# A change to a kernel

A Trainium2 kernel in raw Bass for eight cores. Each change is traced through the code before it is run; then its result is given, and at the end why.

## The inputs

From the reference program:

~~~python
D_MODEL = 1024
BATCH = 8
SEQ = 2048
DEPTH = 2
RET_HEADS = 4
RET_DK = D_MODEL // RET_HEADS
RET_DV = 2 * RET_DK
RET_CHUNK = 128
ROPE_BASE = 10000.0
HGRN_HEADS = 8
HGRN_DK = D_MODEL // HGRN_HEADS
HGRN_DV = D_MODEL // HGRN_HEADS
HGRN_CHUNK = 64
LB_FLOOR = 1e-30
FNET_GROUPS = 4
FNET_WIDTH = D_MODEL
FNET_GROUP_DIM = FNET_WIDTH // FNET_GROUPS
D_FF = 2816
CONV_W = 3
N_BRANCH = 3
EPS = 1e-6
RET_QK_W = RET_HEADS * RET_DK
RET_V_W = RET_HEADS * RET_DV
HGRN_K_W = HGRN_HEADS * HGRN_DK
HGRN_V_W = HGRN_HEADS * HGRN_DV
D_IN = 2 * RET_QK_W + 2 * RET_V_W + 3 * HGRN_K_W + 2 * HGRN_V_W + FNET_WIDTH + N_BRANCH * D_MODEL
def setup_inputs(seed: int = 0) -> dict:
    key = jax.random.key(seed)
    ks = jax.random.split(key, 14)
    f32 = jnp.float32
    def nrm(k, shape, fan_in):
        return jax.random.normal(k, shape, f32) * (fan_in ** -0.5)
    x = jax.random.normal(ks[0], (BATCH, SEQ, D_MODEL), f32)
    positions = jnp.tile(jnp.arange(SEQ, dtype=jnp.int32)[None, :], (BATCH, 1))
    norm_w = 1.0 + 0.05 * jax.random.normal(ks[1], (DEPTH, 4, D_MODEL), f32)
    w_in = nrm(ks[2], (DEPTH, D_MODEL, D_IN), D_MODEL)
    hgrn_lb_logits = jax.random.normal(ks[3], (2, DEPTH, HGRN_K_W), f32)
    hgrn_norm_w = 1.0 + 0.05 * jax.random.normal(ks[4], (DEPTH, HGRN_DV), f32)
    w_ret_o = nrm(ks[5], (DEPTH, RET_V_W, D_MODEL), RET_V_W)
    w_hgrn_o = nrm(ks[6], (DEPTH, HGRN_V_W, D_MODEL), HGRN_V_W)
    w_fnet = nrm(ks[7], (DEPTH, FNET_WIDTH, D_MODEL), FNET_WIDTH)
    w_out = nrm(ks[8], (DEPTH, D_MODEL, D_MODEL), D_MODEL)
    w_up = nrm(ks[9], (DEPTH, D_MODEL, 2 * D_FF), D_MODEL)
    conv_w = nrm(ks[10], (DEPTH, CONV_W, 2 * D_FF), CONV_W)
    conv_b = 0.01 * jax.random.normal(ks[11], (DEPTH, 2 * D_FF), f32)
    w_down = nrm(ks[12], (DEPTH, D_FF, D_MODEL), D_FF)
    return {"x": x, "positions": positions, "norm_w": norm_w, "w_in": w_in,
            "hgrn_lb_logits": hgrn_lb_logits, "hgrn_norm_w": hgrn_norm_w,
            "w_ret_o": w_ret_o, "w_hgrn_o": w_hgrn_o, "w_fnet": w_fnet, "w_out": w_out,
            "w_up": w_up, "conv_w": conv_w, "conv_b": conv_b, "w_down": w_down}
~~~

## The kernel

This version passes the check below. Parts that the changes do not touch are left out, as marked.

~~~python
import contextlib
import numpy as np
import concourse.bass as bass
import concourse.mybir as mybir
from concourse.bass_utils import run_bass_kernel_spmd
F32 = mybir.dt.float32
BF16 = mybir.dt.bfloat16
I32 = mybir.dt.int32
AF = mybir.ActivationFunctionType
ALU = mybir.AluOpType
D = 1024
S = 2048
DEPTH = 2
DFF = 2816
DIN = 15360
NT = 16
NG = 4
EPSV = 1e-6
C_RQ, C_RK, C_RV, C_RG, C_HQ, C_HZF, C_HZB, C_HI, C_HG, C_FU, C_GA = 0, 1024, 2048, 4096, 6144, 7168, 8192, 9216, 10240, 11264, 12288
# ... lines 20 to 26 left out
NPRM = 388
# ... lines 28 to 30 left out
class Steps:
    def __init__(self, sem, known, names):
        self.sem, self.known, self.names, self.n = sem, known, names, 0
    def step(self, *name):
        self.n += 1
        self.names[name] = self.n
        return self.sem, 1
    def here(self, *name):
        self.names[name] = self.n
    def after(self, *name):
        return self.sem, (self.known[name] if self.known else 1)
    def mine(self):
        return self.sem, self.n
class Ring:
    def __init__(self, tiles, sems):
        self.tiles, self.sems, self.k = tiles, sems, 0
    def load(self):
        self.k += 1
        return self.sems[(self.k - 1) % len(self.sems)], 16
    def tile(self, k):
        return self.tiles[k % len(self.tiles)]
    def landed(self, k):
        return self.sems[k % len(self.sems)], 16 * (k // len(self.sems) + 1)
def program(nc, known, names, nlayers):
    dx = nc.dram_tensor("x", [S, D], F32, kind="ExternalInput").ap()
    dpos = nc.dram_tensor("pos", [1, S], I32, kind="ExternalInput").ap()
    dnw = nc.dram_tensor("norm_w", [DEPTH * 4, D], F32, kind="ExternalInput").ap()
    dwin = nc.dram_tensor("w_in", [DEPTH, D, DIN], F32, kind="ExternalInput").ap()
    dwro = nc.dram_tensor("w_ret_o", [DEPTH, 2048, D], F32, kind="ExternalInput").ap()
    dwho = nc.dram_tensor("w_hgrn_o", [DEPTH, D, D], F32, kind="ExternalInput").ap()
    dwfn = nc.dram_tensor("w_fnet", [DEPTH, D, D], F32, kind="ExternalInput").ap()
    dwout = nc.dram_tensor("w_out", [DEPTH, D, D], F32, kind="ExternalInput").ap()
    dwup = nc.dram_tensor("w_up", [DEPTH, D, 2 * DFF], F32, kind="ExternalInput").ap()
    dwdn = nc.dram_tensor("w_down", [DEPTH, DFF, D], F32, kind="ExternalInput").ap()
# ... lines 65 to 71 stand in the diff
    es = contextlib.ExitStack()
    def sem(name):
        return es.enter_context(nc.semaphore(name))
    pe = Steps(sem("pe_done"), known and known["pe"], names["pe"])
    act = Steps(sem("act_done"), known and known["act"], names["act"])
    dve = Steps(sem("dve_done"), known and known["dve"], names["dve"])
    def tile(name, off, shape, dt):
        n = 1
        for d in shape:
            n *= d
        assert off % 4 == 0 and SB0 + off + n * (2 if dt == BF16 else 4) <= SB_END, (name, off, shape)
        t = nc.alloc_sbuf_tensor_at(name, [128, n], dt, offset=SB0 + off)[:]
        if len(shape) > 1:
            ax = " ".join("d%d" % i for i in range(len(shape)))
            t = t.rearrange("p (%s) -> p %s" % (ax, ax), **{"d%d" % i: shape[i] for i in range(len(shape) - 1)})
        return t
    class Map:
        def __init__(self, off):
            self.off = off
        def __call__(self, name, shape, dt):
            n = 2 if dt == BF16 else 4
            for d in shape:
                n *= d
# ... lines 95 to 101 stand in the diff
    def wcols(w, c0, n):
        return w.rearrange("(c p) n -> p c n", p=128)[:, :, c0:c0 + n]
    def rows(d):
        return d.rearrange("(t p) d -> p t d", p=128)
    def four(t):
        return t.rearrange("p (a b) -> p a b", a=4)
    m = Map(0)
    ident = m("ident", [128], BF16)
    onesb = m("onesb", [128], BF16)
    maskf = m("maskf", [128], I32)
    maskb = m("maskb", [128], I32)
    epsb = m("epsb", [1], F32)
    prm = m("prm", [NPRM], F32)
    hp = m("hp", [3, 2, 8], F32)
    cst32 = m("cst32", [512], F32)
    assert m.off <= 6144
    XNT_B = 6144
    MRG_B = XNT_B + 32768
    POOL_B = MRG_B + 65536
    xnT = tile("xnT", XNT_B, [8, S], BF16)
    merged = tile("merged", MRG_B, [8, S], F32)
    m = Map(POOL_B)
    n_nwb = m("n_nwb", [D], F32)
    n_xb = [m("n_xb%d" % i, [D], F32) for i in range(4)]
    n_junk = m("n_junk", [D], F32)
    n_xnb = [m("n_xnb%d" % i, [8, 128], BF16) for i in range(4)]
    n_sc = m("n_sc", [4, 4], F32)
    m = Map(POOL_B)
    r_pi = m("r_pi", [S], I32)
    r_pf = m("r_pf", [S], F32)
    r_u1 = m("r_u1", [S], F32)
    r_cos = m("r_cos", [S], F32)
    r_sin = m("r_sin", [S], F32)
    m = Map(POOL_B)
    r_qT = m("r_qT", [2, S], BF16)
    r_kT = m("r_kT", [2, S], BF16)
# ... lines 138 to 149 left out
    ra = m.off
# ... lines 151 to 154 left out
    r_wro = tile("r_wro", ra + 8192, [4, D], BF16)
    r_wga = Ring([tile("r_wga%d" % i, ra + 2048 * i, [8, 128], BF16) for i in range(4)], [sem("r_wga_in%d" % i) for i in range(4)])
    m = Map(POOL_B)
    h_e0 = m("h_e0", [2, 8], F32)
    h_e1 = m("h_e1", [2, 8], F32)
    h_hoT = m("h_hoT", [8, S], BF16)
    h_q = [m("h_q%d" % d, [S], BF16) for d in range(2)]
    h_k = [m("h_k%d" % d, [S], BF16) for d in range(2)]
    h_V = m("h_V", [NT, 128], BF16)
    h_Sbf = [m("h_Sbf%d" % d, [NT, 128], BF16) for d in range(2)]
    h_gate = m("h_gate", [S], BF16)
# ... lines 166 to 170 left out
    htmp = m.off
    h_q32 = m("h_q32", [512], F32)
    h_sgq = m("h_sgq", [512], F32)
    h_SG = [m("h_SG%d" % d, [512], F32) for d in range(2)]
    h_K = [m("h_K%d" % d, [512], F32) for d in range(2)]
    h_B = [m("h_B%d" % d, [512], F32) for d in range(2)]
    h_D = [m("h_D%d" % d, [512], F32) for d in range(2)]
    h_td = [m("h_td%d" % d, [4], F32) for d in range(2)]
    hend = m.off
    m = Map(htmp)
    h_kTt = [m("h_kTt%d" % d, [NT, 128], BF16) for d in range(2)]
    h_rstd = m("h_rstd", [512], F32)
    h_tq = m("h_tq", [512], F32)
    h_sqb = m("h_sqb", [512], BF16)
# ... lines 185 to 205 stand in the diff
    o_yb = [m("o_yb%d" % i, [D], F32) for i in range(4)]
    o_sc = m("o_sc", [4, 8], F32)
    o_mb = [m("o_mb%d" % i, [8, 128], BF16) for i in range(2)]
    o_w = m("o_w", [8, D], BF16)
    u_actT = tile("u_actT", MRG_B, [22, S], BF16)
    m = Map(MRG_B + 22 * S * 2)
    u_wdn = m("u_wdn", [22, D], BF16)
    uend = m.off
    u_raw = [m("u_raw%d" % i, [S + 2], F32) for i in range(2)]
    u_hc = [m("u_hc%d" % i, [S], F32) for i in range(2)]
    u_w = Ring([m("u_w%d" % i, [8, 128], BF16) for i in range(2)], [sem("u_w_in%d" % i) for i in range(2)])
    m = Map(uend)
    d_nwb = m("d_nwb", [D], F32)
    d_xb = [m("d_xb%d" % i, [D], F32) for i in range(3)]
    d_yb = [m("d_yb%d" % i, [D], F32) for i in range(3)]
    d_sc = m("d_sc", [3, 8], F32)
    cst_in, prm_in = Ring([cst32], [sem("cst_in")]), Ring([prm], [sem("prm_in")])
    nwb_in = Ring([None], [sem("nwb_in")])
# ... lines 224 to 230 stand in the diff
    d_st = Ring(d_yb, [sem("d_st%d" % i) for i in range(3)])
    def x_of(l):
        return rows(dx) if l == 0 else rows(dxs)
    def nk(l, ni):
        return 2 * l + (1 if ni else 0)
    def before_norm(l, ni):
        return ("o", l) if ni else ("u", l - 1)
    def norm_sp(e, l, ni):
        w = before_norm(l, ni)
        if w[1] >= 0:
            e.wait_ge(*dve.after("end", *w))
            ring = o_st if ni else d_st
            for i in range(min(len(ring.sems), ring.k)):
                e.wait_ge(*ring.landed(ring.k - 1 - i))
        e.dma_start(out=n_nwb, in_=dnw[l * 4 + ni:l * 4 + ni + 1, :].partition_broadcast(128)).then_inc(*nwb_in.load())
        src = rows(dxs) if ni else x_of(l)
        for t in range(NT):
            if t >= 4:
                e.wait_ge(*dve.after("xn", l, ni, t - 4))
            e.dma_start(out=n_xb[t % 4], in_=src[:, t, :]).then_inc(*nx_in.load())
    def norm_act(e, l, ni):
# ... lines 252 to 255 left out
        k0 = nk(l, ni) * NT
        def square(t):
            i = t % 4
            e.wait_ge(*act.mine())
            e.activation(out=n_junk, in_=n_xb[i], func=AF.Square, accum_out=n_sc[:, i, 0:1])._wait_ge(*nx_in.landed(k0 + t)).then_inc(*act.step("sq", l, ni, t))
            e.activation(out=n_sc[:, i, 1:2], in_=n_sc[:, i, 0:1], func=AF.Sqrt, scale=1.0 / D, bias=epsb)._wait_ge(*act.mine()).then_inc(*act.step("ms", l, ni, t))
        square(0)
        square(1)
        for t in range(NT):
            if t + 2 < NT:
                square(t + 2)
            e.activation(out=xnT[:, :, t * 128:(t + 1) * 128], in_=psb, func=AF.Copy)._wait_ge(*pe.after("tr", l, ni, t)).then_inc(*act.step("xnT", l, ni, t))
        act.here("end", "n", l, ni)
    def norm_dve(e, l, ni):
        e.wait_ge(*nwb_in.landed(4 * l + (2 if ni else 0)))
# ... lines 271 to 274 left out
        for t in range(NT):
# ... lines 276 to 279 left out
            e.scalar_tensor_tensor(out=n_xnb[i].rearrange("p a b -> p (a b)"), in0=n_xb[i], scalar=n_sc[:, i, 2:3], in1=n_nwb, op0=ALU.mult, op1=ALU.mult)._wait_ge(*dve.mine()).then_inc(*dve.step("xn", l, ni, t))
        dve.here("end", "n", l, ni)
    def norm_pe(e, l, ni):
# ... lines 283 to 286 left out
        for t in range(NT):
            if t >= 1:
                e.wait_ge(*act.after("xnT", l, ni, t - 1))
# ... lines 290 to 295 left out
    def ret_sp(e, l):
        e.wait_ge(*dve.after("end", "n", l, 0))
        e.dma_start(out=r_pi, in_=dpos[0:1, :].partition_broadcast(128)).then_inc(*pos_in.load())
    def ret_pool(e, l):
        e.wait_ge(*dve.after("end", "n", l, 0))
        for h in range(4):
            if h > 0:
                e.wait_ge(*pe.after("g", l, h - 1, 3, 3))
            e.dma_start(out=r_wq, in_=wcols(dwin[l], C_RQ + h * 256, 256)).then_inc(*wqk_in.load())
            e.dma_start(out=r_wk, in_=wcols(dwin[l], C_RK + h * 256, 256)).then_inc(wqk_in.sems[0], 16)
            if h > 0:
                e.wait_ge(*pe.after("y", l, h - 1, 3, 7))
            e.dma_start(out=r_wv, in_=wcols(dwin[l], C_RV + h * 512, 512)).then_inc(*wv_in.load())
            e.dma_start(out=r_mask, in_=dmask[h, :, :]).then_inc(*mask_in.load())
            e.wait_ge(*pe.after("qk", l, h, 1, 3))
            e.dma_start(out=r_wg, in_=wcols(dwin[l], C_RG + h * 512, 512)).then_inc(*wg_in.load())
# ... lines 312 to 318 left out
    def ret_pe(e, l):
        e.wait_ge(*act.after("end", "n", l, 0))
        for h in range(4):
# ... lines 322 to 350 left out
            for g in range(NG):
                gs = slice(g * 512, (g + 1) * 512)
# ... lines 353 to 427 left out
    def ret_dve(e, l):
# ... lines 429 to 432 left out
        e.tensor_tensor(out=r_pf, in0=r_u1, in1=r_pf, op=ALU.subtract)._wait_ge(*dve.mine()).then_inc(*dve.step("ang", l, 0))
        e.tensor_scalar(out=r_u1, in0=r_u1, scalar1=0.25, scalar2=None, op0=ALU.add)._wait_ge(*dve.mine()).then_inc(*dve.step("u2", l))
        e.wait_ge(*dve.mine())
        e.tensor_scalar(out=r_pf, in0=r_u1, scalar1=MAGIC, scalar2=MAGIC, op0=ALU.add, op1=ALU.subtract)._wait_ge(*act.after("sin", l)).then_inc(*dve.step("rnd2", l))
        e.tensor_tensor(out=r_pf, in0=r_u1, in1=r_pf, op=ALU.subtract)._wait_ge(*dve.mine()).then_inc(*dve.step("ang", l, 1))
        e.wait_ge(*act.after("cos", l))
        for h in range(4):
            if h > 0:
                e.wait_ge(*pe.after("sc", l, h - 1, 3, 15))
            for i in range(2):
                dst = (r_qT, r_kT)[i]
                for g in range(NG):
                    gs = slice(g * 512, (g + 1) * 512)
# ... lines 446 to 456 left out
            for g in range(NG):
                gs = slice(g * 512, (g + 1) * 512)
                for j in range(NT):
                    off = 1920 - 128 * j + 512 * g
# ... lines 461 to 472 left out
        for c in range(8):
            for g in range(NG):
                gs = slice(g * 512, (g + 1) * 512)
# ... lines 476 to 508 left out
    def hgrn_pe(e, l):
        e.wait_ge(*act.after("end", "r", l))
        e.wait_ge(*dve.after("end", "r", l))
        for h in range(8):
# ... lines 513 to 550 left out
            def scores(c):
                c0 = c * 128
                ab = bank4(6 + c % 2)
# ... lines 554 to 559 left out
            for c in range(NT):
                g = c // 4
                cs = slice(c * 128, (c + 1) * 128)
# ... lines 563 to 566 left out
                ob = bank4(g % 2)[:, c % 4, :]
# ... lines 568 to 586 left out
        for c in range(8):
# ... lines 588 to 590 left out
            for g in range(NG):
                gs = slice(g * 512, (g + 1) * 512)
# ... lines 593 to 601 left out
    def hgrn_act(e, l):
# ... lines 603 to 608 left out
        for h in range(8):
            for g in range(NG):
                gs = slice(g * 512, (g + 1) * 512)
# ... lines 612 to 654 left out
        for c in range(8):
            for g in range(NG):
# ... lines 657 to 659 left out
                e.activation(out=h_sgt, in_=ps[2 + g % 2], func=AF.Sigmoid)._wait_ge(*pe.after("hga", l, c, g)).then_inc(*act.step("hsga", l, c, g))
        act.here("end", "h", l)
    def hgrn_dve(e, l):
# ... lines 663 to 667 left out
        else:
            e.tensor_tensor(out=h_e0, in0=h_e0, in1=h_e1, op=ALU.add)._wait_ge(*act.after("e1", l)).then_inc(*dve.step("esum", l))
            e.reciprocal(out=h_e0, in_=h_e0)._wait_ge(*dve.mine()).then_inc(*dve.step("erec", l))
            e.tensor_tensor(out=hp[:, 0, :, :], in0=h_e1, in1=h_e0, op=ALU.mult)._wait_ge(*dve.mine()).then_inc(*dve.step("lb", l))
        e.tensor_scalar(out=hp[:, 1, :, :], in0=hp[:, 0, :, :], scalar1=-1.0, scalar2=1.0, op0=ALU.mult, op1=ALU.add)._wait_ge(*dve.mine()).then_inc(*dve.step("lb1", l))
        e.tensor_scalar(out=hp[:, 2, :, :], in0=hp[:, 1, :, :], scalar1=-1.0, scalar2=None, op0=ALU.mult)._wait_ge(*dve.mine()).then_inc(*dve.step("hp", l))
# ... lines 674 to 680 left out
        for h in range(8):
            if h > 0:
                e.wait_ge(*pe.after("o", l, h - 1, NT - 1))
            for g in range(NG):
                gs = slice(g * 512, (g + 1) * 512)
                bb = (g % 2) * 4
                e.wait_ge(*dve.mine())
                e.tensor_tensor(out=h_q32, in0=ps[bb], in1=h_sgq, op=ALU.mult)._wait_ge(*act.after("s3", l, h, g)).then_inc(*dve.step("hq32", l, h, g))
                e.tensor_tensor(out=h_gate[:, gs], in0=ps[bb + 3], in1=h_D[0], op=ALU.mult).then_inc(*dve.step("hgate", l, h, g))
                for d in range(2):
                    e.tensor_scalar(out=h_K[d], in0=h_SG[d], scalar1=hp[:, 2, d, h:h + 1], scalar2=hp[:, 1, d, h:h + 1], op0=ALU.mult, op1=ALU.add).then_inc(*dve.step("hK", l, h, g, d))
                for d in range(2):
                    e.tensor_tensor_scan(out=h_B[d], data0=h_rmk, data1=h_SG[d], initial=0.0, op0=ALU.mult, op1=ALU.add)._wait_ge(*act.after("lnf", l, h, g, d)).then_inc(*dve.step("hB", l, h, g, d))
                e.wait_ge(*dve.mine())
                for d in range(2):
                    if g > 0:
                        e.wait_ge(*act.after("E2", l, h, g - 1, d))
                    e.tensor_tensor(out=h_td[d], in0=four(h_B[d])[:, :, 127], in1=four(h_B[d])[:, :, 63], op=ALU.subtract).then_inc(*dve.step("htd", l, h, g, d))
                e.tensor_tensor(out=four(h_D[0]), in0=four(h_B[0]), in1=four(h_B[0])[:, :, 63:64].broadcast_to([128, 4, 128]), op=ALU.subtract).then_inc(*dve.step("hD", l, h, g, 0))
                e.tensor_tensor(out=h_D[1], in0=h_SG[1], in1=h_B[1], op=ALU.subtract).then_inc(*dve.step("hD1", l, h, g))
                e.wait_ge(*dve.mine())
                e.tensor_tensor(out=four(h_B[1]), in0=four(h_D[1]), in1=four(h_D[1])[:, :, 64:65].broadcast_to([128, 4, 128]), op=ALU.subtract)._wait_ge(*act.after("E1", l, h, g, 1)).then_inc(*dve.step("hD", l, h, g, 1))
                for d in range(2):
                    e.scalar_tensor_tensor(out=h_q[d][:, gs], in0=h_q32, scalar=HSCALE, in1=h_SG[d], op0=ALU.mult, op1=ALU.mult)._wait_ge(*act.after("ep", l, h, g, d)).then_inc(*dve.step("hq", l, h, g, d))
                for d in range(2):
                    e.tensor_tensor(out=h_k[d][:, gs], in0=h_K[d], in1=h_SG[d], op=ALU.mult)._wait_ge(*act.after("em", l, h, g, d)).then_inc(*dve.step("hk", l, h, g, d))
            for g in range(NG):
                e.tensor_copy(out=h_V[:, g * 4:(g + 1) * 4, :], in_=bank4(g))._wait_ge(*pe.after("hv", l, h, g)).then_inc(*dve.step("hV", l, h, g))
            if h > 0:
                e.wait_ge(*act.after("S", l, h - 1, NT - 1, 1))
# ... lines 711 to 713 left out
            for n in range(NT):
                for d in range(2):
                    c = n if d == 0 else NT - 1 - n
                    e.wait_ge(*dve.after("hS", l, h, n - 1, d) if n > 0 else dve.mine())
                    e.scalar_tensor_tensor(out=h_St[d], in0=h_St[d], scalar=h_Esc[d][:, 0, c:c + 1], in1=h_ut[d], op0=ALU.mult, op1=ALU.add)._wait_ge(*act.after("ut", l, h, n, d)).then_inc(*dve.step("hS", l, h, n, d))
            for c in range(NT):
# ... lines 720 to 723 left out
                    e.copy_predicated(out=h_AT[(c % 2) * 2 + d], mask=(maskf, maskb)[d], data=bank4(6 + c % 2)[:, d, :])._wait_ge(*pe.after("a", l, h, c)).then_inc(*dve.step("at", l, h, c, d))
                if c % 4 == 3:
                    g = c // 4
                    gs = slice(g * 512, (g + 1) * 512)
                    e.wait_ge(*dve.mine())
                    e.tensor_tensor(out=h_tq, in0=ps[g % 2], in1=h_rstd, op=ALU.mult)._wait_ge(*act.after("hrstd", l, h, g)).then_inc(*dve.step("htq", l, h, g))
                    e.scalar_tensor_tensor(out=h_hoT[:, h, gs], in0=h_tq, scalar=prm[:, P_HNW + l:P_HNW + l + 1], in1=h_gate[:, gs], op0=ALU.mult, op1=ALU.mult)._wait_ge(*dve.mine()).then_inc(*dve.step("ho", l, h, g))
        for c in range(8):
            for g in range(NG):
                gs = slice(g * 512, (g + 1) * 512)
                e.wait_ge(*dve.mine())
# ... lines 735 to 883 stand in the diff
        e.dma_start(out=o_nwb, in_=dnw[l * 4 + 1:l * 4 + 2, :].partition_broadcast(128)).then_inc(*nwb_in.load())
        for t in range(NT):
            i = t % 4
            if t >= 4:
                e.wait_ge(*dve.after("o_res", l, t - 4))
            e.dma_start(out=o_xb[i], in_=x_of(l)[:, t, :]).then_inc(*ox_in.load())
            if t >= 2:
                e.wait_ge(*dve.after("o_res", l, t - 2))
                e.dma_start(out=rows(dxs)[:, t - 2, :], in_=o_yb[(t - 2) % 4]).then_inc(*o_st.load())
        for t in (NT - 2, NT - 1):
            e.wait_ge(*dve.after("o_res", l, t))
            e.dma_start(out=rows(dxs)[:, t, :], in_=o_yb[t % 4]).then_inc(*o_st.load())
    def mix_pool(e, l):
        e.wait_ge(*dve.after("end", "f", l))
        e.dma_start(out=o_w, in_=dwout[l].rearrange("(c p) n -> p c n", p=128)).then_inc(*wout_in.load())
    def mix_pe(e, l):
        e.wait_ge(*dve.after("end", "f", l))
        e.wait_ge(*wout_in.landed(l))
# ... lines 902 to 909 left out
        pe.here("end", "o", l)
    def mix_act(e, l):
        e.wait_ge(*dve.after("end", "f", l))
        def narrow(t):
            if t >= 2:
                e.wait_ge(*pe.after("wo", l, t - 2))
            e.activation(out=o_mb[t % 2], in_=merged[:, :, t * 128:(t + 1) * 128], func=AF.Copy).then_inc(*act.step("mb", l, t))
        narrow(0)
        for t in range(NT):
# ... lines 919 to 921 left out
            if t >= 4:
                e.wait_ge(*o_st.landed(NT * l + t - 4))
# ... lines 924 to 926 left out
            e.activation(out=o_sc[:, i, 3:4], in_=o_sc[:, i, 2:3], func=AF.Sqrt, scale=1.0 / D, bias=epsb)._wait_ge(*dve.after("o_ss", l, t)).then_inc(*act.step("o_ms", l, t))
        act.here("end", "o", l)
    def mix_dve(e, l):
        e.wait_ge(*nwb_in.landed(4 * l + 1))
        for t in range(NT):
# ... lines 932 to 934 left out
            e.tensor_tensor(out=o_sc[:, i, 2:3], in0=o_sc[:, i, 0:1], in1=o_sc[:, i, 1:2], op=ALU.add)._wait_ge(*act.after("o_q1", l, t)).then_inc(*dve.step("o_ss", l, t))
            e.reciprocal(out=o_sc[:, i, 4:5], in_=o_sc[:, i, 3:4])._wait_ge(*act.after("o_ms", l, t)).then_inc(*dve.step("o_rs", l, t))
            e.wait_ge(*dve.mine())
            for hh in range(2):
                hs = slice(hh * 512, (hh + 1) * 512)
                e.scalar_tensor_tensor(out=o_yb[i][:, hs], in0=ps[(t % 2) * 2 + hh], scalar=o_sc[:, i, 4:5], in1=o_nwb[:, hs], op0=ALU.mult, op1=ALU.mult).then_inc(*dve.step("o_n%d" % hh, l, t))
            e.wait_ge(*dve.mine())
            e.tensor_tensor(out=o_yb[i], in0=o_yb[i], in1=o_xb[i], op=ALU.add)._wait_ge(*ox_in.landed(NT * l + t)).then_inc(*dve.step("o_res", l, t))
        dve.here("end", "o", l)
    def ffn_pool(e, l):
        e.wait_ge(*act.after("end", "n", l, 2))
        e.wait_ge(*dve.after("end", "n", l, 2))
        for f in range(22):
            for i in range(2):
                if f >= 1:
                    e.wait_ge(*pe.after("up", l, f - 1, i, 3))
                e.dma_start(out=u_w.tile(i), in_=wcols(dwup[l], i * DFF + f * 128, 128)).then_inc(*u_w.load())
            if f == 0:
                e.dma_start(out=u_wdn, in_=dwdn[l].rearrange("(f p) n -> p f n", p=128)).then_inc(*wdn_in.load())
    def ffn_pe(e, l):
        e.wait_ge(*act.after("end", "n", l, 2))
        for f in range(22):
            for i in range(2):
                e.wait_ge(*u_w.landed(44 * l + 2 * f + i))
# ... lines 959 to 975 left out
    def ffn_act(e, l):
        e.wait_ge(*dve.after("pad", l))
        for f in range(22):
            for i in range(2):
# ... lines 980 to 984 left out
                for g in range(NG):
                    gs = slice(g * 512, (g + 1) * 512)
# ... lines 987 to 1028 left out
    def ffn_sp(e, l):
# ... lines 1030 to 1039 left out
        for t in (NT - 2, NT - 1):
            e.wait_ge(*dve.after("d_res", l, t))
            e.dma_start(out=dst[:, t, :], in_=d_yb[t % 3]).then_inc(*d_st.load())
    block = es.enter_context(nc.Block())
    @block.sync
    def _(e):
        e.dma_start(out=cst32, in_=dcst[:, :]).then_inc(*cst_in.load())
        e.dma_start(out=prm, in_=dprm[:, :]).then_inc(*prm_in.load())
# ... lines 1048 to 1053 left out
        for i in range(3):
            e.wait_ge(*d_st.landed(d_st.k - 1 - i))
# ... lines 1056 to 1075 left out
    def _(e):
        e.wait_ge(*dve.after("consts"))
        e.wait_ge(*prm_in.landed(0))
# ... lines 1079 to 1087 left out
    def _(e):
        e.wait_ge(*cst_in.landed(0))
        for i, t in enumerate((ident, onesb, maskf, maskb)):
            e.tensor_copy(out=t, in_=cst32[:, i * 128:(i + 1) * 128]).then_inc(*dve.step("const"))
        e.memset(epsb, EPSV).then_inc(*dve.step("consts"))
        e.wait_ge(*prm_in.landed(0))
# ... lines 1094 to 1101 left out
    es.close()
# ... lines 1103 to 1109 left out
    return nc
def _constants():
    cst = np.zeros((128, 512), np.float32)
    cst[:, 0:128] = np.eye(128, dtype=np.float32)
    cst[:, 128:256] = 1.0
    s_ = np.arange(128)[:, None]; t_ = np.arange(128)[None, :]
    cst[:, 256:384] = (s_ <= t_).astype(np.float32)
    cst[:, 384:512] = (s_ >= t_).astype(np.float32)
    gam = 1.0 - 2.0 ** (-5.0 - np.arange(4, dtype=np.float64))
    m_ = np.arange(128)[:, None]; c_ = np.arange(3968)[None, :]
    rmask = np.stack([(256.0 ** -0.5) * g ** np.abs(c_ - 1920 - m_) for g in gam]).astype(np.float32)
# ... lines 1121 to 1131 stand in the diff
    if "nc" not in _CACHE:
# ... lines 1133 to 1139 stand in the diff
    prm[:, P_HNW:P_HNW + 2] = np.asarray(hgrn_norm_w, f32).T
    prm[:, P_CW:P_CW + 264] = np.asarray(conv_w, f32).reshape(DEPTH, 3, 44, 128).transpose(3, 0, 1, 2).reshape(128, 264)
    prm[:, P_CB:P_CB + 88] = np.asarray(conv_b, f32).reshape(DEPTH, 44, 128).transpose(2, 0, 1).reshape(128, 88)
    prm[:, P_IF] = (10000.0 ** (-np.arange(128, dtype=np.float32) / np.float32(128))).astype(f32)
# ... lines 1144 to 1150 stand in the diff
    res = run_bass_kernel_spmd(nc, in_maps, core_ids=list(range(8)))
    return np.stack([np.asarray(r["out"], f32) for r in res.results], axis=0)
~~~

## The check

Each version is built for the chip and then run in the instruction-level simulator with its race detector on. The run must end, and the outputs must be finite and agree with the reference within bounds. A version can fail by a data race, a semaphore race, a deadlock, NaN or inf, wrong values, a read of memory that it has not written, or a refusal by the build. The simulator fills memory that was never written with NaN and refuses most reads of bytes that still belong to an earlier tile.

## Change 1, to the kernel above

~~~diff
--- before.py
+++ after.py
@@ -65,7 +65,8 @@
     dprm = nc.dram_tensor("prm", [128, NPRM], F32, kind="ExternalInput").ap()
     dmask = nc.dram_tensor("rmask", [4, 128, 3968], F32, kind="ExternalInput").ap()
     dcg = nc.dram_tensor("cg", [2, 256, 256], F32, kind="ExternalInput").ap()
-    ddft = nc.dram_tensor("dft", [2, S, S], F32, kind="ExternalInput").ap()
+    ddft = nc.dram_tensor("dft", [4, 512, 512], F32, kind="ExternalInput").ap()
+    dfrow = nc.dram_tensor("frow", [128, 520], F32, kind="ExternalInput").ap()
     dcst = nc.dram_tensor("cst", [128, 512], F32, kind="ExternalInput").ap()
     dout = nc.dram_tensor("out", [S, D], F32, kind="ExternalOutput").ap()
     dxs = nc.dram_tensor("xs", [S, D], F32, kind="Internal").ap()
@@ -95,7 +96,8 @@
             t = tile(name, self.off, shape, dt)
             self.off += (n + 63) // 64 * 64
             return t
-    ps = [es.enter_context(nc.psum_tensor("ps%d" % b, [128, 512], F32))[:] for b in range(8)]
+    pt = es.enter_context(nc.psum_tensor("pt", [128, 4096], F32))[:]
+    ps = [pt[:, b * 512:(b + 1) * 512] for b in range(8)]
     def bank4(b):
         return ps[b].rearrange("p (a n) -> p a n", a=4)
     psb = ps[7].bitcast(BF16).rearrange("p (a b) -> p a b", a=8)
@@ -185,21 +187,26 @@
     h_sgt = tile("h_sgt", htmp, [512], F32)
     h_w = Ring([tile("h_w%d" % i, max(hend, m.off) + 2048 * i, [8, 128], BF16) for i in range(8)], [sem("h_w_in%d" % i) for i in range(8)])
     m = Map(POOL_B)
-    f_A = m("f_A", [NT, D], BF16)
-    f_B = m("f_B", [NT, D], BF16)
-    fend = m.off
-    f_Zc = m("f_Zc", [8, 256], BF16)
-    f_Zs = m("f_Zs", [8, 256], BF16)
-    f_fu = [m("f_fu%d" % i, [2, 256], BF16) for i in range(2)]
-    f_cg = m("f_cg", [2, 256], BF16)
-    f_sg = m("f_sg", [2, 256], BF16)
-    f_wfn = m("f_wfn", [8, D], BF16)
-    f_wfu = Ring([m("f_wfu%d" % i, [8, 256], BF16) for i in range(2)], [sem("f_wfu_in%d" % i) for i in range(2)])
-    m = Map(fend)
-    f_y = m("f_y", [8, 512], F32)
-    f_sgt = m("f_sgt", [512], F32)
-    f_tab = Ring([m("f_tab%d" % i, [512], BF16) for i in range(12)], [sem("f_tab_in%d" % i) for i in range(12)])
-    f_wga = Ring([m("f_wga%d" % i, [8, 128], BF16) for i in range(4)], [sem("f_wga_in%d" % i) for i in range(4)])
+    f_Z = [m("f_Z%d" % q, [4, D], BF16) for q in range(4)]
+    f_Zr = m("f_Zr", [D], BF16)
+    f_tab = [m("f_tab%d" % q, [4, 512], BF16) for q in range(4)]
+    f_row = m("f_row", [520], BF16)
+    f_cg = m("f_cg", [2, 2, 256], BF16)
+    fa = m.off
+    f_fold = [[m("f_fold%d_%d" % (i, q), [512], BF16) for q in range(4)] for i in range(4)]
+    f_mid = m("f_mid", [8], BF16)
+    fb = m.off
+    f_ehi = [m("f_ehi%d" % i, [2052], F32) for i in range(2)]
+    f_o = m("f_o", [1028], F32)
+    f_wfu = Ring([m("f_wfu%d" % i, [8, 128], BF16) for i in range(6)], [sem("f_wfu_in%d" % i) for i in range(6)])
+    m = Map(fb)
+    f_y = m("f_y", [8, S], BF16)
+    f_qt = m("f_qt", [1024], F32)
+    f_wfn = tile("f_wfn", fa, [8, D], BF16)
+    m = Map(POOL_B)
+    f_wga = Ring([m("f_wga%d" % i, [8, 128], BF16) for i in range(8)], [sem("f_wga_in%d" % i) for i in range(8)])
+    f_sg = [m("f_sg%d" % i, [512], F32) for i in range(2)]
+    f_tq = [m("f_tq%d" % i, [512], F32) for i in range(2)]
     m = Map(POOL_B)
     o_nwb = m("o_nwb", [D], F32)
     o_xb = [m("o_xb%d" % i, [D], F32) for i in range(4)]
@@ -224,7 +231,7 @@
     nx_in = Ring(n_xb, [sem("nx_in%d" % i) for i in range(4)])
     pos_in = Ring([r_pi], [sem("pos_in")])
     wqk_in, wv_in, mask_in, wg_in, wro_in = (Ring([None], [sem(n)]) for n in ("wqk_in", "wv_in", "mask_in", "wg_in", "wro_in"))
-    cg_in, wfn_in, wout_in, wdn_in = (Ring([None], [sem(n)]) for n in ("cg_in", "wfn_in", "wout_in", "wdn_in"))
+    cg_in, ftab_in, wfn_in, wout_in, wdn_in = (Ring([None], [sem(n)]) for n in ("cg_in", "ftab_in", "wfn_in", "wout_in", "wdn_in"))
     ox_in = Ring(o_xb, [sem("ox_in%d" % i) for i in range(4)])
     o_st = Ring(o_yb, [sem("o_st%d" % i) for i in range(4)])
     dx_in = Ring(d_xb, [sem("dx_in%d" % i) for i in range(3)])
@@ -735,149 +742,175 @@
                 e.tensor_tensor(out=h_tq, in0=ps[g % 2], in1=h_sgt, op=ALU.mult)._wait_ge(*act.after("hsga", l, c, g)).then_inc(*dve.step("htq2", l, c, g))
                 e.tensor_tensor(out=merged[:, c, gs], in0=merged[:, c, gs], in1=h_tq, op=ALU.add)._wait_ge(*dve.mine()).then_inc(*dve.step("hy", l, c, g))
         dve.here("end", "h", l)
-    units = [(tg, G) for tg in range(8) for G in range(4)]
     def fft_pool(e, l):
         e.wait_ge(*dve.after("end", "h", l))
-        e.dma_start(out=f_cg, in_=dcg[0].rearrange("(c p) n -> p c n", p=128)).then_inc(*cg_in.load())
-        e.dma_start(out=f_sg, in_=dcg[1].rearrange("(c p) n -> p c n", p=128)).then_inc(cg_in.sems[0], 16)
+        for ct in range(8):
+            if ct == 1:
+                e.dma_start(out=f_cg, in_=dcg.rearrange("z (c p) n -> p z c n", p=128)).then_inc(*cg_in.load())
+            if ct >= 6:
+                e.wait_ge(*pe.after("fu", l, ct - 6))
+            e.dma_start(out=f_wfu.tile(8 * l + ct), in_=wcols(dwin[l], C_FU + ct * 128, 128)).then_inc(*f_wfu.load())
+        for q in range(4):
+            e.dma_start(out=f_tab[q], in_=ddft[q].rearrange("(t p) m -> p t m", p=128)).then_inc(ftab_in.sems[0], 16)
+        e.dma_start(out=f_row, in_=dfrow[:, :]).then_inc(*ftab_in.load())
+        e.wait_ge(*pe.after("fzr", l))
         e.dma_start(out=f_wfn, in_=dwfn[l].rearrange("(c p) n -> p c n", p=128)).then_inc(*wfn_in.load())
-        for i, (tg, G) in enumerate(units):
-            if i >= 2:
-                e.wait_ge(*pe.after("fu", l, i - 2))
-            e.dma_start(out=f_wfu.tile(i), in_=wcols(dwin[l], C_FU + G * 256, 256)).then_inc(*f_wfu.load())
-        e.wait_ge(*pe.after("ab", l, 7, 1, 1, 1))
-        n, kw = 0, 0
-        for kg in range(NG):
-            for i in range(NT):
-                for s in range(2):
-                    if n >= 12:
-                        e.wait_ge(*pe.after("dft", l, n - 12))
-                    e.dma_start(out=f_tab.tile(128 * l + n), in_=ddft[s, i * 128:(i + 1) * 128, kg * 512:(kg + 1) * 512]).then_inc(*f_tab.load())
-                    n += 1
-            for c in range(8):
-                if kw >= 4:
-                    e.wait_ge(*pe.after("fga", l, (kw - 4) // 8, (kw - 4) % 8))
-                e.dma_start(out=f_wga.tile(32 * l + kw), in_=wcols(dwin[l], C_GA + 2048 + c * 128, 128)).then_inc(*f_wga.load())
-                kw += 1
+        e.wait_ge(*pe.after("fp", l, 7))
+        for c in range(8):
+            e.dma_start(out=f_wga.tile(8 * l + c), in_=wcols(dwin[l], C_GA + 2048 + c * 128, 128)).then_inc(*f_wga.load())
     def fft_pe(e, l):
         e.wait_ge(*dve.after("end", "h", l))
-        def fu(i):
-            tg, G = units[i]
-            e.wait_ge(*f_wfu.landed(32 * l + i))
-            if i >= 2:
-                e.wait_ge(*act.after("fu", l, i - 2))
+        def fu(ct):
+            e.wait_ge(*f_wfu.landed(8 * l + ct))
+            for b in (2, 3, 0, 1):
+                if ct > 0 and b == 2:
+                    e.wait_ge(*act.after("fhi", l, ct - 1))
+                elif ct > 0 and b == 0:
+                    e.wait_ge(*dve.after("fo", l, ct - 1))
+                for k in range(8):
+                    r = e.matmul(ps[b], lhsT=f_wfu.tile(8 * l + ct)[:, k, :], rhs=xnT[:, k, b * 512:(b + 1) * 512], start=k == 0, stop=k == 7)
+                if b == 3:
+                    r.then_inc(*pe.step("fuh", l, ct))
+                elif b == 1:
+                    r.then_inc(*pe.step("fu", l, ct))
+        def fz(G):
+            if G == 0:
+                e.wait_ge(cg_in.sems[0], 16 * (l + 1))
+            for q in range(4):
+                if q >= 2 or G > 0:
+                    e.wait_ge(*(act.after("fz", l, G, q - 2) if q >= 2 else act.after("fz", l, G - 1, q + 2)))
+                e.wait_ge(*dve.after("fold", l, 2 * G + 1, q))
+                for j in range(4):
+                    ob = pt[:, (4 + 2 * (q % 2)) * 512 + j * 256:(4 + 2 * (q % 2)) * 512 + (j + 1) * 256]
+                    for cc in range(2):
+                        r = e.matmul(ob, lhsT=f_fold[(2 * G + cc) % 4][q][:, j * 128:(j + 1) * 128], rhs=f_cg[:, q // 2, cc, :], start=cc == 0, stop=cc == 1)
+                r.then_inc(*pe.step("fz", l, G, q))
+        for ct in range(8):
+            fu(ct)
+            if ct in (2, 4, 6):
+                fz(ct // 2 - 1)
+        e.wait_ge(*dve.after("fmid", l, 7))
+        e.wait_ge(*dve.after("fo", l, 7))
+        for G in range(4):
             for cc in range(2):
+                r = e.matmul(pt[0:1, G * 256:(G + 1) * 256], lhsT=f_mid[:, 2 * G + cc:2 * G + cc + 1], rhs=f_cg[:, 0, cc, :], start=cc == 0, stop=cc == 1)
+        r.then_inc(*pe.step("fzr", l))
+        fz(3)
+        e.wait_ge(ftab_in.sems[0], 80 * (l + 1))
+        e.wait_ge(*act.after("fzr", l))
+        for c in range(8):
+            cs = slice(c * 128, (c + 1) * 128)
+            b0 = 4 * (c % 2)
+            if c >= 2:
+                e.wait_ge(*dve.after("fy", l, c - 2))
+            else:
+                e.wait_ge(*act.after("fz", l, 3, 3))
+            for q, b in ((3, 2), (2, 3), (0, 0), (1, 1)):
+                for j in range(4):
+                    r = e.matmul(ps[b0 + b], lhsT=f_Z[q][:, j, cs], rhs=f_tab[q][:, j, :], start=j == 0, stop=j == 3 and q in (1, 2))
+                if q == 3:
+                    for j in range(4):
+                        e.matmul(ps[b0 + b][:, 0:1], lhsT=f_Z[0][:, j, cs], rhs=f_row[:, 512 + j:513 + j], start=False, stop=False)
+                    r = e.matmul(ps[b0 + b][:, 0:1], lhsT=f_Zr[0:1, cs], rhs=f_row[0:1, 516:517], start=False, stop=True)
+                elif q == 0:
+                    r = e.matmul(ps[b0 + b], lhsT=f_Zr[0:1, cs], rhs=f_row[0:1, 0:512], start=False, stop=True)
+                if q == 2:
+                    r.then_inc(*pe.step("fq", l, c))
+            r.then_inc(*pe.step("fp", l, c))
+        e.wait_ge(*wfn_in.landed(l))
+        e.wait_ge(*dve.after("fy", l, 7))
+        for c in range(8):
+            e.wait_ge(*f_wga.landed(8 * l + c))
+            for g in range(NG):
+                gs = slice(g * 512, (g + 1) * 512)
+                b0 = 2 * (g % 4)
+                n = c * NG + g
+                if n >= 4:
+                    e.wait_ge(*dve.after("ft", l, c - 1, g))
                 for k in range(8):
-                    r = e.matmul(ps[(i % 2) * 2 + cc][:, 0:256], lhsT=f_wfu.tile(i)[:, k, cc * 128:(cc + 1) * 128], rhs=xnT[:, k, tg * 256:(tg + 1) * 256], start=k == 0, stop=k == 7)
-            r.then_inc(*pe.step("fu", l, i))
-        fu(0)
-        e.wait_ge(cg_in.sems[0], 32 * (l + 1))
-        for i, (tg, G) in enumerate(units):
-            if i + 1 < len(units):
-                fu(i + 1)
-            e.wait_ge(*act.after("fu", l, i))
-            if G == 0 and tg > 0:
-                e.wait_ge(*act.after("ab", l, tg - 1, 1, 1, 0))
-                e.wait_ge(*dve.after("ab", l, tg - 1, 1, 1, 1))
-            elif G > 0:
-                e.wait_ge(*dve.after("zz", l, i - 1, 1, 1))
-            for z in range(2):
-                for c2 in range(2):
-                    for cc in range(2):
-                        r = e.matmul(ps[4 + 2 * z + c2][:, 0:256], lhsT=(f_cg, f_sg)[z][:, cc, c2 * 128:(c2 + 1) * 128], rhs=f_fu[i % 2][:, cc, :], start=cc == 0, stop=cc == 1)
-                    r.then_inc(*pe.step("zz", l, i, z, c2))
-            if G == 3:
-                e.wait_ge(*dve.after("zz", l, i, 1, 1))
-                if tg == 0:
-                    e.wait_ge(*wfn_in.landed(l))
-                n = 0
-                for t2 in range(2):
-                    for z in range(2):
-                        for half in range(2):
-                            if n >= 4:
-                                e.wait_ge(*(act if half == 0 else dve).after("ab", l, tg, t2 - 1, z, half))
-                            for c in range(8):
-                                r = e.matmul(ps[4 + n % 4], lhsT=(f_Zc, f_Zs)[z][:, c, t2 * 128:(t2 + 1) * 128], rhs=f_wfn[:, c, half * 512:(half + 1) * 512], start=c == 0, stop=c == 7)
-                            r.then_inc(*pe.step("ab", l, tg, t2, z, half))
-                            n += 1
-        e.wait_ge(*act.after("ab", l, 7, 1, 1, 0))
-        e.wait_ge(*dve.after("ab", l, 7, 1, 1, 1))
-        n, kw = 0, 0
-        for kg in range(NG):
-            ks = slice(kg * 512, (kg + 1) * 512)
-            for i in range(NT):
-                for s in range(2):
-                    e.wait_ge(*f_tab.landed(128 * l + n + s))
-                for c in range(8):
-                    if i == 0 and kg > 0:
-                        if c < 2:
-                            e.wait_ge(*act.after("fsg", l, kg - 1, 6 + c))
-                        else:
-                            e.wait_ge(*act.after("fy", l, kg - 1, c))
-                    e.matmul(ps[c], lhsT=f_A[:, i, c * 128:(c + 1) * 128], rhs=f_tab.tile(128 * l + n), start=i == 0, stop=False)
-                    r = e.matmul(ps[c], lhsT=f_B[:, i, c * 128:(c + 1) * 128], rhs=f_tab.tile(128 * l + n + 1), start=False, stop=i == NT - 1)
-                r.then_inc(*pe.step("dft", l, n))
-                pe.here("dft", l, n + 1)
-                n += 2
-            for c in range(8):
-                e.wait_ge(*f_wga.landed(32 * l + kw))
-                if c < 2:
-                    e.wait_ge(*act.after("fy", l, kg, 1))
-                else:
-                    e.wait_ge(*act.after("fsg", l, kg, c - 2))
+                    r = e.matmul(ps[b0], lhsT=f_wga.tile(8 * l + c)[:, k, :], rhs=xnT[:, k, gs], start=k == 0, stop=k == 7)
+                r.then_inc(*pe.step("fga", l, c, g))
                 for k in range(8):
-                    r = e.matmul(ps[c % 2], lhsT=f_wga.tile(32 * l + kw)[:, k, :], rhs=xnT[:, k, ks], start=k == 0, stop=k == 7)
-                r.then_inc(*pe.step("fga", l, kg, c))
-                kw += 1
+                    r = e.matmul(ps[b0 + 1], lhsT=f_wfn[:, k, c * 128:(c + 1) * 128], rhs=f_y[:, k, gs], start=k == 0, stop=k == 7)
+                r.then_inc(*pe.step("fw", l, c, g))
         pe.here("end", "f", l)
     def fft_act(e, l):
         e.wait_ge(*pe.after("end", "h", l))
-        e.wait_ge(*dve.after("end", "h", l))
-        def fu(i):
-            if i >= 2:
-                e.wait_ge(*pe.after("zz", l, i - 2, 1, 1))
-            for cc in range(2):
-                r = e.activation(out=f_fu[i % 2][:, cc, :], in_=ps[(i % 2) * 2 + cc][:, 0:256], func=AF.Copy)._wait_ge(*pe.after("fu", l, i)).then_inc(*act.step("fu", l, i))
-        fu(0)
-        for i, (tg, G) in enumerate(units):
-            if i + 1 < len(units):
-                fu(i + 1)
-            if G == 3:
-                n = 0
-                for t2 in range(2):
-                    for z in range(2):
-                        e.activation(out=(f_A, f_B)[z][:, tg * 2 + t2, 0:512], in_=ps[4 + n % 4], func=AF.Copy)._wait_ge(*pe.after("ab", l, tg, t2, z, 0)).then_inc(*act.step("ab", l, tg, t2, z, 0))
-                        n += 2
-        for kg in range(NG):
-            if kg > 0:
-                e.wait_ge(*dve.after("fm", l, kg - 1, 7))
-            for c in range(8):
-                e.activation(out=f_y[:, c, :], in_=ps[c], func=AF.Copy)._wait_ge(*pe.after("dft", l, (kg * NT + NT - 1) * 2)).then_inc(*act.step("fy", l, kg, c))
-            for c in range(8):
-                if c > 0:
-                    e.wait_ge(*dve.after("fmul", l, kg, c - 1))
-                e.activation(out=f_sgt, in_=ps[c % 2], func=AF.Sigmoid)._wait_ge(*pe.after("fga", l, kg, c)).then_inc(*act.step("fsg", l, kg, c))
+        e.wait_ge(*dve.after("fpad", l))
+        def fz(G):
+            for q in range(4):
+                zb = (4 + 2 * (q % 2)) * 512
+                e.activation(out=f_Z[q][:, :, G * 256:(G + 1) * 256], in_=pt[:, zb:zb + 1024].rearrange("p (a b) -> p a b", a=4), func=AF.Copy)._wait_ge(*pe.after("fz", l, G, q)).then_inc(*act.step("fz", l, G, q))
+        for ct in range(8):
+            if ct >= 2:
+                e.wait_ge(*dve.after("fold", l, ct - 2, 3))
+                e.wait_ge(*dve.after("fmid", l, ct - 2))
+            e.activation(out=f_ehi[ct % 2][:, 1024:2048], in_=pt[:, 1024:2048], func=AF.Copy)._wait_ge(*pe.after("fuh", l, ct)).then_inc(*act.step("fhi", l, ct))
+            if ct in (3, 5, 7):
+                fz((ct - 3) // 2)
+        e.activation(out=f_Zr[0:1, :], in_=pt[0:1, 0:1024], func=AF.Copy)._wait_ge(*pe.after("fzr", l)).then_inc(*act.step("fzr", l))
+        fz(3)
+        for c in range(8):
+            b0 = 4 * (c % 2)
+            if c == 0:
+                e.wait_ge(*dve.after("fold", l, 7, 3))
+                e.wait_ge(*dve.after("fmid", l, 7))
+                e.wait_ge(*pe.after("fu", l, 7))
+            else:
+                e.wait_ge(*dve.after("fy", l, c - 1))
+            e.activation(out=f_qt, in_=pt[:, (b0 + 2) * 512:(b0 + 4) * 512], func=AF.Copy)._wait_ge(*pe.after("fq", l, c)).then_inc(*act.step("fq", l, c))
+            e.activation(out=f_y[:, c, 1024:1025], in_=ps[b0 + 2][:, 0:1], func=AF.Copy).then_inc(*act.step("fy1", l, c))
+            e.activation(out=f_y[:, c, 0:1], in_=ps[b0][:, 0:1], func=AF.Copy)._wait_ge(*pe.after("fp", l, c)).then_inc(*act.step("fy0", l, c))
+        for c in range(8):
+            for g in range(NG):
+                n = c * NG + g
+                if n >= 2:
+                    e.wait_ge(*dve.after("ft", l, (n - 2) // 4, (n - 2) % 4))
+                elif n == 0:
+                    e.wait_ge(*pe.after("fp", l, 7))
+                e.activation(out=f_sg[n % 2], in_=ps[2 * (g % 4)], func=AF.Sigmoid)._wait_ge(*pe.after("fga", l, c, g)).then_inc(*act.step("fsg", l, c, g))
         act.here("end", "f", l)
     def fft_dve(e, l):
         e.wait_ge(*pe.after("end", "h", l))
+        e.wait_ge(*act.after("end", "h", l))
         e.wait_ge(*dve.after("end", "h", l))
-        for i, (tg, G) in enumerate(units):
-            if G == 0 and tg > 0:
-                e.wait_ge(*pe.after("ab", l, tg - 1, 1, 1, 1))
-            for z in range(2):
-                for c2 in range(2):
-                    e.tensor_copy(out=(f_Zc, f_Zs)[z][:, G * 2 + c2, :], in_=ps[4 + 2 * z + c2][:, 0:256])._wait_ge(*pe.after("zz", l, i, z, c2)).then_inc(*dve.step("zz", l, i, z, c2))
-            if G == 3:
-                n = 1
-                for t2 in range(2):
-                    for z in range(2):
-                        e.tensor_copy(out=(f_A, f_B)[z][:, tg * 2 + t2, 512:1024], in_=ps[4 + n % 4])._wait_ge(*pe.after("ab", l, tg, t2, z, 1)).then_inc(*dve.step("ab", l, tg, t2, z, 1))
-                        n += 2
-        for kg in range(NG):
-            ks = slice(kg * 512, (kg + 1) * 512)
-            for c in range(8):
-                e.tensor_tensor(out=f_y[:, c, :], in0=f_y[:, c, :], in1=f_sgt, op=ALU.mult)._wait_ge(*act.after("fsg", l, kg, c)).then_inc(*dve.step("fmul", l, kg, c))
-                e.tensor_tensor(out=merged[:, c, ks], in0=merged[:, c, ks], in1=f_y[:, c, :], op=ALU.add)._wait_ge(*dve.mine()).then_inc(*dve.step("fm", l, kg, c))
+        for i in range(2):
+            e.memset(f_ehi[i][:, 2048:2049], 0.0).then_inc(*dve.step("fpad", l))
+        e.memset(f_o[:, 1024:1025], 0.0).then_inc(*dve.step("fpad", l))
+        e.wait_ge(*dve.mine())
+        for ct in range(8):
+            x = f_ehi[ct % 2]
+            fold = f_fold[ct % 4]
+            e.wait_ge(*act.after("fhi", l, ct))
+            if ct > 0:
+                e.wait_ge(*dve.mine())
+            e.tensor_tensor(out=x[:, 0:1024], in0=pt[:, 0:1024], in1=x[:, 2048:1024:-1], op=ALU.add)._wait_ge(*pe.after("fu", l, ct)).then_inc(*dve.step("fe", l, ct))
+            e.tensor_tensor(out=f_o[:, 0:1024], in0=pt[:, 0:1024], in1=x[:, 2048:1024:-1], op=ALU.subtract).then_inc(*dve.step("fo", l, ct))
+            if ct >= 4:
+                e.wait_ge(*pe.after("fz", l, ct // 2 - 2, 3))
+            e.wait_ge(*dve.mine())
+            e.tensor_tensor(out=fold[0], in0=x[:, 0:512], in1=x[:, 1024:512:-1], op=ALU.add).then_inc(*dve.step("fold", l, ct, 0))
+            e.tensor_tensor(out=fold[1], in0=x[:, 0:512], in1=x[:, 1024:512:-1], op=ALU.subtract).then_inc(*dve.step("fold", l, ct, 1))
+            e.tensor_tensor(out=fold[2], in0=f_o[:, 1:513], in1=f_o[:, 1023:511:-1], op=ALU.add).then_inc(*dve.step("fold", l, ct, 2))
+            e.tensor_tensor(out=fold[3], in0=f_o[:, 0:512], in1=f_o[:, 1024:512:-1], op=ALU.subtract).then_inc(*dve.step("fold", l, ct, 3))
+            e.tensor_copy(out=f_mid[:, ct:ct + 1], in_=x[:, 512:513]).then_inc(*dve.step("fmid", l, ct))
+        for c in range(8):
+            b0 = 4 * (c % 2)
+            y = f_y[:, c, :]
+            e.wait_ge(*act.after("fy0", l, c))
+            e.tensor_tensor(out=y[:, 2:1024:2], in0=ps[b0][:, 1:512], in1=f_qt[:, 1:512], op=ALU.subtract).then_inc(*dve.step("fy_", l, c, 0))
+            e.tensor_tensor(out=y[:, 2046:1024:-2], in0=ps[b0][:, 1:512], in1=f_qt[:, 1:512], op=ALU.add).then_inc(*dve.step("fy_", l, c, 1))
+            e.tensor_tensor(out=y[:, 1:1024:2], in0=ps[b0 + 1], in1=f_qt[:, 512:1024], op=ALU.subtract).then_inc(*dve.step("fy_", l, c, 2))
+            e.tensor_tensor(out=y[:, 2047:1024:-2], in0=ps[b0 + 1], in1=f_qt[:, 512:1024], op=ALU.add).then_inc(*dve.step("fy", l, c))
+        for c in range(8):
+            for g in range(NG):
+                gs = slice(g * 512, (g + 1) * 512)
+                n = c * NG + g
+                if n >= 2:
+                    e.wait_ge(*dve.after("fm", l, (n - 2) // 4, (n - 2) % 4))
+                e.wait_ge(*act.after("fsg", l, c, g))
+                e.tensor_tensor(out=f_tq[n % 2], in0=ps[2 * (g % 4) + 1], in1=f_sg[n % 2], op=ALU.mult)._wait_ge(*pe.after("fw", l, c, g)).then_inc(*dve.step("ft", l, c, g))
+                e.tensor_tensor(out=merged[:, c, gs], in0=merged[:, c, gs], in1=f_tq[n % 2], op=ALU.add)._wait_ge(*dve.mine()).then_inc(*dve.step("fm", l, c, g))
         dve.here("end", "f", l)
     def mix_sp(e, l):
         e.wait_ge(*dve.after("end", "f", l))
@@ -1121,11 +1154,19 @@
     i_ = np.arange(256, dtype=np.float64)
     ang = 2 * np.pi * np.outer(i_, i_) / 256.0
     cg = np.stack([np.cos(ang), np.sin(ang)]).astype(np.float32) / 16.0
-    n_ = np.arange(S, dtype=np.int64)
-    nk = (np.outer(n_, n_) % S).astype(np.float64)
-    ang = 2 * np.pi * nk / S
-    dft = np.stack([np.cos(ang), -np.sin(ang)]).astype(np.float32) / np.float32(np.sqrt(S))
-    return cst, rmask, cg, dft
+    n_ = np.arange(512, dtype=np.float64)[:, None]
+    m_ = np.arange(512, dtype=np.float64)[None, :]
+    w = np.pi / 1024.0
+    dft = np.stack([np.cos(w * n_ * 2 * m_), np.cos(w * n_ * (2 * m_ + 1)), np.sin(w * (n_ + 1) * (2 * m_ + 1)), np.sin(w * n_ * 2 * m_)])
+    dft[2, 511, :] *= 0.5
+    dft[3, 0, :] = 0.0
+    frow = np.zeros((128, 520))
+    frow[0, 0:512] = np.cos(np.pi * m_[0])
+    frow[:, 512:516] = np.cos(np.pi * n_).reshape(4, 128).T
+    frow[0, 516] = 1.0
+    dft = (dft / np.sqrt(S)).astype(np.float32)
+    frow = (frow / np.sqrt(S)).astype(np.float32)
+    return cst, rmask, cg, dft, frow
 _CACHE = {}
 def kernel(x, positions, norm_w, w_in, hgrn_lb_logits, hgrn_norm_w, w_ret_o, w_hgrn_o, w_fnet, w_out,
            w_up, conv_w, conv_b, w_down):
@@ -1133,7 +1174,7 @@
         _CACHE["nc"] = build_program()
         _CACHE["const"] = _constants()
     nc = _CACHE["nc"]
-    cst, rmask, cg, dft = _CACHE["const"]
+    cst, rmask, cg, dft, frow = _CACHE["const"]
     f32 = np.float32
     prm = np.zeros((128, NPRM), f32)
     prm[:, P_LBL:P_LBL + 32] = np.asarray(hgrn_lb_logits, f32).reshape(2, DEPTH, 8, 128).transpose(3, 0, 1, 2).reshape(128, 32)
@@ -1144,7 +1185,7 @@
     shared = dict(norm_w=np.ascontiguousarray(np.asarray(norm_w, f32).reshape(DEPTH * 4, D)),
                   w_in=np.asarray(w_in, f32), w_ret_o=np.asarray(w_ret_o, f32), w_hgrn_o=np.asarray(w_hgrn_o, f32),
                   w_fnet=np.asarray(w_fnet, f32), w_out=np.asarray(w_out, f32), w_up=np.asarray(w_up, f32),
-                  w_down=np.asarray(w_down, f32), prm=prm, rmask=rmask, cg=cg, dft=dft, cst=cst)
+                  w_down=np.asarray(w_down, f32), prm=prm, rmask=rmask, cg=cg, dft=dft, frow=frow, cst=cst)
     xs = np.asarray(x, f32)
     pos = np.asarray(positions, np.int32)
     in_maps = [dict(shared, x=np.ascontiguousarray(xs[b]), pos=np.ascontiguousarray(pos[b:b + 1])) for b in range(8)]
~~~

### Trace

1. Hunks in order.
- `ddft` becomes [4,512,512]; `dfrow` [128,520] is new.
- The eight PSUM tensors become views of one `pt` [128,4096], with `ps[b]` 512 columns each.
- The `f_*` SBUF map is replaced: `f_Z`, `f_Zr`, `f_tab`, `f_row`, `f_cg`, four sets of `f_fold`, `f_mid`, two `f_ehi`, `f_o`, a six-slot `f_wfu`, `f_y`, `f_qt`, `f_wfn` over the folds, an eight-slot `f_wga`, `f_sg`, `f_tq`.
- `ftab_in` is a new one-semaphore Ring.
- The five `fft_*` bodies are rewritten: `fu` in banks 0-3, `fz` in banks 4-7, the DFT in all banks, the gate and projection in all banks.
- `_constants` and `kernel` pass the new tables.

2. Space. POOL_B = 6144 + 32768 + 65536 = 104448. `f_Z` is 4 × 8192 = 32768, `f_Zr` 2048, `f_tab` 16384, `f_row` 1040 padded to 1088, and `f_cg` 2048, so fa = 54336. The folds are 16 × 1024 = 16384 and `f_mid` is 64, so fb = 70784. The first tail is 2 × 8256 + 4160 + 12288 = 32960. The second is 32768 + 4096 = 36864, ending at 107648. The top is 212096 bytes plus SB0.
The ffn map of the passing code tops out at 38912 + 90112 + 45056 + 16512 + 16384 + 4096 = 211072. `SB0` and `SB_END` are in lines left out. The Trainium skill's SBUF page gives about 208 KiB usable, which is 212992. The sum is below that by 896 before SB0, so nothing printed shows a refusal.

3. PSUM view. `pt` is 16 KiB per partition, the whole of PSUM. `ps[b]` still covers exactly one bank. Every matmul output stays in one bank: `ob` for q even starts at 2048 + 256j, for q odd at 3072 + 256j. Two j share a bank, but the group of j=0 is finished before the `start` of j=1 clears the bits, and clearing bits leaves data in place. This closes.

4. Names read before being written on DVE. `x[:, 2048:1024:-1]` covers columns 2048 down to 1025. ACT writes 1024:2048, and `e.memset(f_ehi[i][:, 2048:2049], 0.0)` writes the last column. `f_o[:, 1024:512:-1]` needs `f_o[1024]`, which is also memset. `x[:, 1024:512:-1]` takes 1024 from ACT. All bytes have writers.

5. `fu` on PE. Banks are taken in the order 2, 3, 0, 1. For ct > 0, bank 2 waits for `act.after("fhi", l, ct - 1)` and bank 0 for `dve.after("fo", l, ct - 1)`. `fuh` is incremented by the last matmul of bank 3, `fu` by that of bank 1. For ct=1 ACT has copied banks 2-3 of ct=0, and DVE has read banks 0-1 twice. These waits can be met.

6. How do `fz` on PE and `fz` on ACT interleave? PE issues:
`for ct in range(8): fu(ct); if ct in (2, 4, 6): fz(ct // 2 - 1)`.
That is fu(0), fu(1), fu(2), fz(0), fu(3), fu(4), fz(1), fu(5), fu(6), fz(2), fu(7), then `fzr` and fz(3).
ACT issues at each ct the `f_ehi` copy, which waits on `pe.after("fuh", l, ct)`, and only afterwards `if ct in (3, 5, 7): fz((ct - 3) // 2)`. That is fhi(0), fhi(1), fhi(2), fhi(3), fz(0), fhi(4), fhi(5), fz(1), and so on.

7. Running PE's fz(0) at l=0. It waits for `cg_in.sems[0]` at 16, which the one `f_cg` load meets. For q=0, `if q >= 2 or G > 0` is false. The wait on `dve.after("fold", 0, 1, 0)` needs fold 1, and DVE reaches it after fu(1). Eight matmuls go to banks 4-5 and increment `("fz", 0, 0, 0)`. For q=1 the same happens in banks 6-7.
For q=2 the line `e.wait_ge(*(act.after("fz", l, G, q - 2) if q >= 2 else ...))` becomes a wait for ACT step `("fz", 0, 0, 0)`, the evacuation of banks 4-5.

8. Can ACT reach that step? On ACT, fz(0) q=0 stands after the ct=3 copy. That copy carries `_wait_ge(*pe.after("fuh", l, ct))` with ct=3, so PE's count must reach the step named `("fuh", 0, 3)`. PE creates that step in fu(3), which follows fz(0) in its stream.
So PE stands in fz(0) at q=2 waiting for ACT's `("fz",0,0,0)`, while ACT stands at the ct=3 copy waiting for PE's `("fuh",0,3)`. Is there an earlier way past? PE's increments before the stall are fuh/fu for ct 0, 1, 2 and fz q=0, 1; in one monotone counter these all lie below the number of `("fuh",0,3)`. Nothing else increments `pe_done`, since `Steps.step` numbers PE's own instructions only.

9. Could a queue reorder rescue it? The Trainium skill's TensorE page lets only LDWEIGHTS be pulled ahead, with matmuls in program order, and ScalarE's queue is strict FIFO. The wait on PE is a separate instruction before the q=2 matmuls, so fu(3) cannot overtake it. ACT likewise cannot run fz(0) before the copy in front of it. The cycle holds whatever the timing.

10. Do the other engines stop earlier? ACT at ct=2 waits on `("fold", 0, 0, 3)` and `("fmid", 0, 0)`, which DVE gives from ct=0. At ct=3 it waits for fold 1, also given. DVE finishes ct=2 and then waits for `("fhi", 0, 3)`. GpSimd loads ct=6 after `pe.after("fu", 0, 0)` and ct=7 after `("fu", 0, 1)`, the tables into fresh bytes, and then waits for `("fzr", 0)`. All engines come to rest there.

11. Races before the stall. `f_ehi` slot 0 is rewritten at ct=2, after fold 0 and `fmid` 0. `f_o` is rewritten by DVE after `dve.mine()`. The rereads of `f_ehi` wait for `fhi`, and the fold reads follow another `dve.mine()`. Banks 4-7 were last used in hgrn; `fft_pe` waits for `dve.after("end", "h", l)`, whose last DVE steps follow the last `hsga`. No race appears in this stretch.

12. Operands. DVE's `fe` and `fo` take one input from PSUM and one from SBUF, which the rule of at most one PSUM tensor input allows. The fp32-to-bf16 loads go through GpSimd, which may cast. The reversed slices depend on the builder, and no printed line refuses them.

13. Weighing. The cycle between PE's fz(0) q=2 and ACT's ct=3 copy is certain on every schedule, at the first layer, before anything later in the fft can matter. The tight space total is the only competing possibility and is not shown to overflow. The forecast is that the run never ends.

Verdict before the run: it deadlocks (chance of passing: 3 in 100).

### Result

The version deadlocked.

~~~text
DeadlockException: Deadlock detected!
simulate(): machine quiescent with 10 timeline(s) still parked — deadlock:
  Core 0: ACT waits for PE, PE waits for ACT.
  Core 0: ACT is stuck at I-30545 (Activation, kernel.py:848): pe_done (Sem100) is 1544 and must be >= 1547. PE I-11007 (Matmult, kernel.py:786) would add 1, but comes 9 instructions after I-10998, where PE is stuck; 2201 more instructions would add to it.
  Core 0: PE is stuck at I-10998 (EventSemaphore, just before kernel.py:786): act_done (Sem101) is 1525 and must be >= 1527. ACT I-30545 (Activation, kernel.py:848) would add 1, but ACT is stuck at it; 2750 more instructions would add to it.
  Core 0: DVE is stuck at I-37176 (EventSemaphore, just before kernel.py:887): act_done (Sem101) is 1525 and must be >= 1526. ACT I-30545 (Activation, kernel.py:848) would add 1, but ACT is stuck at it; 2750 more instructions would add to it.
  Core 0: SP is stuck at I-258 (EventSemaphore, just before kernel.py:917): dve_done (Sem102) is 1952 and must be >= 2083. DVE I-37178 (TensorTensor, kernel.py:887) would add 1, but comes 2 instructions after I-37176, where DVE is stuck; 2822 more instructio
~~~

## Trying a fix

Step 8 found it: ACT's 1547 is `("fuh", 0, 3)`, after q=2 and q=3 (1545, 1546); PE's 1527 is ACT's `("fz", 0, 0, 0)`, after the stuck copy's 1526. ACT must evacuate in PE's order. The second edit guards the `f_wfn` overlay.

~~~diff
--- before.py
+++ after.py
@@ -754,5 +754,5 @@
             e.dma_start(out=f_tab[q], in_=ddft[q].rearrange("(t p) m -> p t m", p=128)).then_inc(ftab_in.sems[0], 16)
         e.dma_start(out=f_row, in_=dfrow[:, :]).then_inc(*ftab_in.load())
-        e.wait_ge(*pe.after("fzr", l))
+        e.wait_ge(*pe.after("fz", l, 3, 3))
         e.dma_start(out=f_wfn, in_=dwfn[l].rearrange("(c p) n -> p c n", p=128)).then_inc(*wfn_in.load())
         e.wait_ge(*pe.after("fp", l, 7))
@@ -847,6 +847,6 @@
                 e.wait_ge(*dve.after("fmid", l, ct - 2))
             e.activation(out=f_ehi[ct % 2][:, 1024:2048], in_=pt[:, 1024:2048], func=AF.Copy)._wait_ge(*pe.after("fuh", l, ct)).then_inc(*act.step("fhi", l, ct))
-            if ct in (3, 5, 7):
-                fz((ct - 3) // 2)
+            if ct in (2, 4, 6):
+                fz(ct // 2 - 1)
         e.activation(out=f_Zr[0:1, :], in_=pt[0:1, 0:1024], func=AF.Copy)._wait_ge(*pe.after("fzr", l)).then_inc(*act.step("fzr", l))
         fz(3)
~~~

ACT now drains `fz(0)` before the ct=3 copy, so PE passes q=2; folds 1, 3 and 5 need no later ACT step. Behind the deadlock lay a race: `f_wfn` covers all sixteen folds, yet its load waited only for `fzr`, before `fz(3)` reads slots 2 and 3. Waiting for `("fz", l, 3, 3)` orders it and adds no cycle. The untried later matmul groups and reversed slices remain the risk. Chance of passing: 84 in 100.

The patched version passed the check.

The run confirms that the patched kernel ends, without a reported race and with right values; it was not run on a chip. The first edit cures the deadlock. The second was never tested alone. ACT's stream is not the only one that could be moved: by the code, PE's `if ct in (2, 4, 6):` could move to 3, 5, 7 with `fz((ct - 3) // 2)` instead, which was not run.

## Why change 1 failed

The rule is from the code: two in-order streams hang when each waits for a step that stands behind the other's wait. Before the change PE and ACT both ran `fu(i + 1)` ahead of unit i's remaining work, in one order. The Trainium skill's TensorE page keeps matmuls in program order and makes ScalarE strict FIFO, so these waits would hang a chip too (not run).

The trace in hindsight. The forecast was right, by the right cause. Steps 6 to 9 decided it, and the message's counters agree with them.

Step 1 is false in one count: the diff rewrites four `fft_*` bodies (pool, pe, act, dve), not five. Step 13 is false in its "only competing possibility": step 12 had also left the reversed slices to the builder.

The trace also missed a fault that stands behind the deadlock and so could not come first. Step 1 noted `f_wfn` "over the folds", but no step tested the wait of its load. The overlay is exact: `f_wfn` is 8 × 1024 × 2 = 16384 bytes at `fa`, as much as the 16 folds. `("fzr", l)` precedes fz(3), so by the code the load is unordered with the fold reads of fz(3). No run showed that race; the patched version's load waits for `pe.after("fz", l, 3, 3)`.

Step 2 rested on the left-out `SB0` and `SB_END`, and step 12 on the builder's reversed slices; the simulator's start settles both for the build.

To carry over. When two engines' streams hand buffers back and forth, write both in program order and check that each evacuation stands before any wait on a step that the other engine issues after it needs that evacuation. Where a load overlays a buffer, check that it is ordered after every earlier read and write of those bytes.
